# A change to a kernel

A Trainium2 kernel in Tile. Each change is traced through the code before it is run; then its result is given, and at the end why.

## The inputs

From the reference program:

~~~python
D_MODEL = 1024
BATCH = 1
SEQ = 512
DEPTH = 4
N_MIXERS = 4
N_CONV_LAYERS = (DEPTH + 3) // 4
N_HGRN_LAYERS = (DEPTH + 2) // 4
N_MLSTM_LAYERS = (DEPTH + 1) // 4
N_SB_LAYERS = DEPTH // 4
D_FF = 2816
FFN_CONV = 3
CONV_WIDTH = 31
HGRN_EXPAND = 128
HGRN_HEADS = D_MODEL // HGRN_EXPAND
HGRN_FDIM = HGRN_HEADS * HGRN_EXPAND
HGRN_VDIM = D_MODEL // HGRN_HEADS
HGRN_CHUNK = 32
MLSTM_INNER = 2 * D_MODEL
MLSTM_HEADS = 4
MLSTM_HDIM = MLSTM_INNER // MLSTM_HEADS
MLSTM_CONV = 4
MLSTM_QKV_BLOCK = 4
MLSTM_CHUNK = 64
SB_HEADS = 16
SB_HDIM = D_MODEL // SB_HEADS
SB_BLOCK = 128
DN_ALPHA = (2.0 * DEPTH) ** 0.25
DN_BETA = (8.0 * DEPTH) ** -0.25
LN_EPS = 1e-5
RMS_EPS = 1e-6
kernel_name = 'hybrid_interleaved_conditioned_trunk'
~~~

The reference program's inputs, by name, type and shape:

~~~text
x: float32 [1, 512, 1024]
c: float32 [1, 1024]
ada_w: float32 [4, 1024, 6144]
ada_b: float32 [4, 6144]
post_ln_g: float32 [4, 2, 1024]
post_ln_b: float32 [4, 2, 1024]
ffn_w_up: float32 [4, 1024, 5632]
ffn_conv_w: float32 [4, 3, 5632]
ffn_conv_b: float32 [4, 5632]
ffn_w_down: float32 [4, 2816, 1024]
cc_w_pw1: float32 [1, 1024, 2048]
cc_b_pw1: float32 [1, 2048]
cc_dw_w: float32 [1, 31, 1024]
cc_dw_b: float32 [1, 1024]
cc_ln_g: float32 [1, 1024]
cc_ln_b: float32 [1, 1024]
cc_w_pw2: float32 [1, 1024, 1024]
cc_b_pw2: float32 [1, 1024]
hg_lb_logits: float32 [4, 1024]
hg_w_in: float32 [1, 1024, 4096]
hg_norm_g: float32 [1, 128]
hg_w_out: float32 [1, 1024, 1024]
ml_w_up: float32 [1, 1024, 4096]
ml_conv_w: float32 [1, 4, 2048]
ml_conv_b: float32 [1, 2048]
ml_w_q: float32 [1, 512, 4, 4]
ml_w_k: float32 [1, 512, 4, 4]
ml_w_v: float32 [1, 512, 4, 4]
ml_w_gates: float32 [1, 6144, 8]
ml_b_gates: float32 [1, 8]
ml_norm_g: float32 [1, 2048]
ml_skip: float32 [1, 2048]
ml_w_down: float32 [1, 2048, 1024]
sb_w_qkv: float32 [1, 1024, 3072]
sb_w_out: float32 [1, 1024, 1024]
~~~

## The kernel

This version passes the check below. Parts that the changes do not touch are left out, as marked.

~~~python
import math
from contextlib import ExitStack, contextmanager
import numpy as np
import concourse.bass as bass
import concourse.tile as tile
from concourse import mybir
from concourse._compat import with_exitstack
F32 = mybir.dt.float32
F32R = mybir.dt.float32r
AF = mybir.ActivationFunctionType
ALU = mybir.AluOpType
PSUM = bass.MemoryType.PSUM
P = 128
D = 1024
T = 512
KD = D // P
NT = T // P
DEPTH = 4
D_FF = 2816
NF = D_FF // P
ALPHA = (2.0 * DEPTH) ** 0.25
LN_EPS = 1e-5
RMS_EPS = 1e-6
I32 = mybir.dt.int32
CONV_W = 31
CONV_G = 7
CONV_PE = 4 * CONV_G
HC = 32
QKS = 6
STEPS = dict(q0=-1.69, k0=-0.87, z0=-0.6, z1=-0.39, s0=-0.19, w0=0.2, s1=0.3, w1=0.5, m0=1.13)
# ... lines 31 to 36 stand in the diff
FB = 4
WBUFS = 3
TAIL = 3
HEAD = 3
C_CONVW, C_CONVB, C_ADAB, C_PG, C_PB, C_MIX = 0, 132, 176, 224, 240, 256
def pack_up(w):
    k, n = w.shape
    return w.reshape(k // P, P, n // P, P).transpose(2, 1, 0, 3).reshape(n // P, P, (k // P) * P)
def pack_down(w):
    k, n = w.shape
    a = w.reshape(k // (2 * P), 2, P, n // T, T)
    return a.transpose(3, 0, 2, 1, 4).reshape((n // T) * (k // (2 * P)), P, 2 * T)
def cols(v):
    return v.reshape(-1, P).T
def pack(inp):
    a = {k: np.asarray(v) for k, v in inp.items()}
# ... lines 53 to 55 left out
    o["ident"] = np.eye(P, dtype=np.float32)
    for i in range(DEPTH):
        o[f"ada{i}"] = a["ada_w"][i].T.reshape(48, P, D)
        mix = []
# ... lines 60 to 62 left out
        elif i == 1:
            mix = [cols(a["hg_lb_logits"].reshape(-1))]
        elif i == 2:
            mix = [cols(a["ml_conv_w"][0].reshape(-1)), cols(a["ml_conv_b"][0]), cols(a["ml_norm_g"][0]),
                   cols(a["ml_skip"][0])]
        par = np.concatenate(
            [cols(a["ffn_conv_w"][i].reshape(-1)), cols(a["ffn_conv_b"][i]), cols(a["ada_b"][i]),
             cols(a["post_ln_g"][i].reshape(-1)), cols(a["post_ln_b"][i].reshape(-1))] + mix, axis=1)
# ... lines 71 to 90 left out
    p_, f_ = np.arange(P)[:, None], np.arange(P)[None, :]
# ... lines 92 to 115 left out
class Trunk:
    def __init__(self, ctx, tc, ins, out):
        self.ctx, self.tc, self.nc, self.ins, self.out = ctx, tc, tc.nc, ins, out
        nc = self.nc
        E = ctx.enter_context
        self.const = E(tc.tile_pool(name="const", bufs=1))
        self.wp = E(tc.tile_pool(name="wp", bufs=2))
        self.xp = E(tc.tile_pool(name="xp", bufs=1))
        self.sp = E(tc.tile_pool(name="sp", bufs=2))
        self.ps = E(tc.tile_pool(name="ps", bufs=1, space=PSUM))
        self.psum(mm="012345", tr="67")
        self.ident = self.const.tile([P, P], F32, name="ident")
# ... lines 128 to 145 left out
        self.due = None
# ... lines 147 to 149 left out
    def psum(self, **tags):
        self.turn = {tag: [int(b) for b in banks] for tag, banks in tags.items()}
# ... lines 152 to 177 left out
        for _ in range(n):
# ... lines 179 to 184 left out
    def unit(self, w, u, name, gate=None, rowc=None, pool=None, bufs=WBUFS, prio=WPRIO):
        nc = self.nc
        pool = pool or self.wp
        with self.tc.high_priority(offset=prio):
            raw = self.wp.tile([P, D], F32, tag="raw", bufs=3, name=f"r_{name}_{u}")
            nc.sync.dma_start(out=raw, in_=w[u])
            if gate is not None:
                r = raw.rearrange("p (a c) -> p a c", a=2)
                gr = gate.rearrange("p (a c) -> p a c", a=1).broadcast_to([P, 2, T])
                if rowc is None:
                    nc.vector.tensor_tensor(out=r, in0=r, in1=gr, op=ALU.mult)
                else:
                    nc.vector.scalar_tensor_tensor(out=r, in0=r, scalar=rowc, in1=gr, op0=ALU.mult, op1=ALU.mult)
            return self.parts(raw, f"{name}_{u}", pool, bufs)
# ... lines 199 to 206 left out
    def bank(self, name, tag="mm"):
        b = self.turn[tag].pop(0)
        self.turn[tag].append(b)
        return self.ps.tile([P, T], F32, tag=f"bank{b}", name=name)
    @contextmanager
    def together(self, *ready):
        traced = self.nc.cur_bb.bb.instructions
        n = len(traced)
        with self.tc.manual_schedule(engines={mybir.EngineType.PE}), self.tc.high_priority(offset=GPRIO):
            yield
        first = next(z for z in self.nc.cur_bb.bb.instructions[n:] if type(z).__name__ == "InstMatmult")
        for r in ready:
            self.tc.add_manual_dep(first, r.ins.name, mybir.DependencyInfo(mybir.DependencyClass.Sync, mybir.DependencyReason.DATA),
                                   reason="together")
    def trbank(self, name):
        return self.bank(name, "tr")
    def up_mm(self, ps, hl, c0, c1, ks=range(KD)):
        n = 3 * ks[0]
        for k in ks:
            wh, wl = (z[:, k * P:(k + 1) * P] for z in hl)
            for a, b in ((wh, self.hh), (wh, self.hl), (wl, self.hh)):
                self.nc.tensor.matmul(ps[:, c0:c1], a, b[:, k, c0:c1], start=(n == 0), stop=(n == 3 * KD - 1))
                n += 1
    def up_head(self, w, us, name):
        hl = {}
        for u in us:
            hl[u] = self.unit(w, u, name)
            self.pre[u] = self.bank(f"p_{name}_{u}")
            self.up_mm(self.pre[u], hl[u], 0, T // 2)
        for u in us:
            self.up_mm(self.pre[u], hl[u], T // 2, T)
    def up(self, w, u, name, fills=1):
        if u in self.pre:
            ps = self.pre.pop(u)
        else:
            hl = self.unit(w, u, name)
            ps = self.bank(f"p_{name}_{u}")
            self.up_mm(ps, hl, 0, T)
        self.fill(fills)
        return ps
    def ring(self, pool, src, name, keep=False, slots=None):
        nc = self.nc
        memo = {}
        def act(k, h):
            key = k if keep else (k, h)
# ... lines 252 to 258 stand in the diff
                    nc.scalar.copy(ah, src[k])
                    nc.vector.tensor_tensor(out=al, in0=src[k], in1=ah.bitcast(F32), op=ALU.subtract)
                memo[key] = ah, al
            return memo[key]
        return act
    def down(self, w, nk, act, name, halves, evict, head=0, tail=0, gate=None, rowc=None, early=0, turn=None):
        npair = nk // 2
        def load(h, kp):
            return self.unit(w, h * npair + kp, name, None if gate is None else gate[:, h * T:(h + 1) * T], rowc)
        def mm(bank, h, t, kp, hl, first, last):
            for a in range(2):
                ah, al = act(2 * kp + a, h)
                ts_ = slice(t * P, (t + 1) * P)
                wh, wl = (z[:, a * T:(a + 1) * T] for z in hl)
                for n, (l, r) in enumerate(((ah, wh), (al, wh), (ah, wl))):
                    self.nc.tensor.matmul(bank, l[:, ts_], r, start=(kp == first and a == n == 0),
                                          stop=(kp == last and a == 1 and n == 2))
        if early:
            hls = [load(0, kp) for kp in range(early)]
            for t0 in (0, 2):
                banks = [self.bank(f"pe_{name}_{t0 + t}") for t in range(2)]
                for kp in range(early):
                    for t in range(2):
                        mm(banks[t], 0, t0 + t, kp, hls[kp], 0, early - 1)
                for t in range(2):
                    evict(0, t0 + t, banks[t], True)
            self.psum(**turn)
        for h in range(halves):
            banks = [self.bank(f"p_{name}_{h}_{t}") for t in range(NT)]
            k0 = early if h == 0 else 0
            nh = head if h == 0 else 0
            nt = tail if h == halves - 1 else 0
            end = npair - 1
            hls = [load(h, kp) for kp in range(k0, nh)]
            for t0 in (0, 2):
                for kp in range(k0, nh):
                    for t in (t0, t0 + 1):
                        mm(banks[t], h, t, kp, hls[kp], k0, end)
            for kp in range(max(nh, k0), npair - nt):
                hl = load(h, kp)
                for t in range(NT):
                    mm(banks[t], h, t, kp, hl, k0, end)
            hls = [load(h, kp) for kp in range(npair - nt, npair)]
            for t in range(NT):
# ... lines 303 to 308 stand in the diff
        gb = ep.tile([P, D], F32, name=f"gate{i}_{which}")
        if not (which == 1 and i):
            for q in range(2):
                dg = self.sp.tile([P, T], F32, tag="u", bufs=4, name=f"dg{i}_{which}_{q}")
                for j in range(4):
                    nc.vector.tensor_scalar(out=dg[:, j * P:(j + 1) * P], in0=self.ident,
                                            scalar1=gc[:, 4 * q + j:4 * q + j + 1], scalar2=None, op0=ALU.mult)
                ps = self.bank(f"gb{i}_{which}_{q}", tag)
                nc.tensor.matmul(ps, self.onesr.bitcast(F32), dg, start=True, stop=True)
                nc.scalar.copy(gb[:, q * T:(q + 1) * T], ps)
            return gb
        name = f"dg{i}_{which}"
        raw = self.wp.tile([P, D], F32, tag="raw", bufs=3, name=f"r_{name}")
        nc.vector.tensor_tensor(out=raw.rearrange("p (a c) -> p a c", a=KD),
                                in0=self.ident.rearrange("p (a c) -> p a c", a=1).broadcast_to([P, KD, P]),
                                in1=gc[:, 0:KD].rearrange("p (a c) -> p a c", c=1).broadcast_to([P, KD, P]), op=ALU.mult)
        hl = self.parts(raw, name)
        for q in range(2):
            ps = self.bank(f"gb{i}_{which}_{q}", tag)
            for z in range(2):
                nc.tensor.matmul(ps, self.onesr, hl[z][:, q * T:(q + 1) * T], start=(z == 0), stop=(z == 1))
            nc.scalar.copy(gb[:, q * T:(q + 1) * T], ps)
        return gb
    def post_rows(self, i, which, tile):
        nc = self.nc
        rows = []
        for n in ("png", "pnb"):
            r = tile(f"{n}{i}_{which}")
            nc.sync.dma_start(out=r, in_=self.ins[f"{n}{i}"][which:which + 1, :].broadcast_to([P, D]))
            rows.append(r)
        return rows
    def settle(self):
        nc = self.nc
        if self.due is None:
            return
        g, b = self.post_rows(*self.due, lambda n: self.wp.tile([P, D], F32, tag="raw", bufs=3, name=n))
        self.due = None
        for t in range(NT):
            nc.vector.tensor_tensor(out=self.X[t], in0=self.X[t], in1=g, op=ALU.mult)
            nc.vector.tensor_tensor(out=self.X[t], in0=self.X[t], in1=b, op=ALU.add)
    def mod_cols(self, i, which, prev):
        nc = self.nc
        ac = self.adac[i]
        sh = ac[:, (0 if which == 0 else 24):][:, :KD]
        sc = ac[:, (8 if which == 0 else 32):][:, :KD]
# ... lines 354 to 363 left out
    def new_h(self, name):
        self.hh = self.xp.tile([P, KD, T], F32R, tag="hh", name=f"hh_{name}")
        self.hl = self.xp.tile([P, KD, T], F32R, tag="hl", name=f"hl_{name}")
    def make_h(self, n, t, G, B, name):
        nc = self.nc
        ts_ = slice(t * P, (t + 1) * P)
        for q in range(2):
            ps = self.trbank(f"tr_{name}_{t}_{q}")
            for j in range(4):
                k = 4 * q + j
                nc.tensor.transpose(ps[:, j * P:(j + 1) * P], n[:, k * P:(k + 1) * P], self.ident)
            hf = self.sp.tile([P, 4, P], F32, tag="u", bufs=4, name=f"hf_{name}_{t}_{q}")
            for j in range(4):
                k = 4 * q + j
                if q == 0:
                    nc.scalar.activation(out=hf[:, j, :], in_=ps[:, j * P:(j + 1) * P], func=AF.Identity,
                                         scale=G[:, k:k + 1], bias=B[:, k:k + 1])
                else:
                    nc.vector.tensor_scalar(out=hf[:, j, :], in0=ps[:, j * P:(j + 1) * P], scalar1=G[:, k:k + 1],
                                            scalar2=B[:, k:k + 1], op0=ALU.mult, op1=ALU.add)
            hh = self.hh[:, 4 * q:4 * q + 4, ts_]
            nc.scalar.copy(hh, hf)
            (nc.gpsimd if q == 0 else nc.vector).tensor_tensor(out=self.hl[:, 4 * q:4 * q + 4, ts_], in0=hf,
                                                               in1=hh.bitcast(F32), op=ALU.subtract)
    def first_h(self, i, w=None, us=(), name=None):
        nc, tc = self.nc, self.tc
        G, B = self.mod_cols(i, 0, None)
        self.new_h("first")
        with tc.tile_pool(name="start", bufs=1, side="right", reuse_waits="tile") as st:
            hl = []
            for u in us:
                self.pre[u] = self.bank(f"p_{name}_{u}")
            for k in range(KD):
                self.ada_unit(st, 8)
                self.ada_unit(st, 8)
                ps = self.trbank(f"tr_first_{k}")
                for t in range(NT):
                    nc.tensor.transpose(ps[:, t * P:(t + 1) * P], self.X[t][:, k * P:(k + 1) * P], self.ident)
                hf = self.sp.tile([P, T], F32, tag="u", bufs=4, name=f"hf_first_{k}")
                nc.scalar.activation(out=hf, in_=ps, func=AF.Identity, scale=G[:, k:k + 1], bias=B[:, k:k + 1])
                nc.scalar.copy(self.hh[:, k, :], hf)
                nc.vector.tensor_tensor(out=self.hl[:, k, :], in0=hf, in1=self.hh[:, k, :].bitcast(F32), op=ALU.subtract)
                for n in range(min(k, len(us))):
                    self.up_mm(self.pre[us[n]], hl[n], 0, T, [k])
# ... lines 408 to 422 stand in the diff
            nc.vector.tensor_tensor(out=bias, in0=bias, in1=gate, op=ALU.mult)
            for t in range(NT):
                nc.vector.scalar_tensor_tensor(out=self.X[t], in0=self.X[t], scalar=ALPHA, in1=bias, op0=ALU.mult, op1=ALU.add)
            alpha = 1.0
        if nxt is not None:
            G, B = self.mod_cols(nxt[0], nxt[1], (i, which))
        st = {}
        begun = set()
        def evict(h, t, ps, partial=False):
            hs = slice(h * T, (h + 1) * T)
            a = 1.0 if (h, t) in begun else alpha
            if partial:
                begun.add((h, t))
                nc.vector.scalar_tensor_tensor(out=self.X[t][:, hs], in0=self.X[t][:, hs], scalar=a, in1=ps,
                                               op0=ALU.mult, op1=ALU.add)
                return
            if h == 0:
                st[t] = self.sp.tile([P, 2, 6], F32, tag="st", bufs=4, name=f"st_{name}_{t}")
            X = self.X[t]
            nc.vector.scalar_tensor_tensor(out=X[:, hs], in0=X[:, hs], scalar=a, in1=ps, op0=ALU.mult, op1=ALU.add)
            nc.vector.bn_stats(out=st[t][:, h, :], in_=X[:, hs])
            if h == 0:
                return
            mv = self.rstd(st[t], name + str(t))
            if nxt is None:
                for q in range(2):
                    hs = slice(q * T, (q + 1) * T)
                    nc.vector.scalar_tensor_tensor(out=X[:, hs], in0=X[:, hs], scalar=mv[:, 0:1], in1=pg[:, hs],
                                                   op0=ALU.subtract, op1=ALU.mult)
                    nc.vector.scalar_tensor_tensor(out=X[:, hs], in0=X[:, hs], scalar=mv[:, 2:3], in1=pb[:, hs],
                                                   op0=ALU.mult, op1=ALU.add)
                    nc.sync.dma_start(out=self.out[t * P:(t + 1) * P, hs], in_=X[:, hs])
                return
            self.normalise(X, X, mv, split=False)
            if t == 0:
                self.new_h(name)
            self.make_h(X, t, G, B, name)
        return gate, evict
    def rstd(self, st, name):
# ... lines 462 to 464 left out
        nc.vector.tensor_scalar(out=mv[:, 1:2], in0=mv[:, 1:2], scalar1=LN_EPS, scalar2=None, op0=ALU.add)
# ... lines 466 to 478 left out
    def conformer(self, nxt):
        nc, tc, ins = self.nc, self.tc, self.ins
# ... lines 481 to 488 left out
        with tc.tile_pool(name="cf", bufs=1, reuse_waits="tile") as op, ExitStack() as es, \
                tc.tile_pool(name="cd", bufs=1, space=bass.MemoryType.DRAM) as dr:
# ... lines 491 to 494 left out
            cf = es.enter_context(tc.tile_pool(name="cg", bufs=1, reuse_waits="tile"))
# ... lines 496 to 509 left out
            for j in range(KD):
                pa = self.up(ins["pw1"], j, "pw1", fills=1)
                pg = self.up(ins["pw1"], KD + j, "pw1", fills=2)
                sg = self.sp.tile([P, T], F32, tag="u", bufs=4, name=f"sg{j}")
# ... lines 514 to 528 left out
                for g in range(CONV_G):
                    for cb in range(4):
                        nc.tensor.matmul(pc[32 * cb:32 * cb + 32, :], lw[:, g * 4 + cb, :],
                                         R[:, cb, nd + 4 * g:nd + 4 * g + T], start=(g == 0), stop=(g == CONV_G - 1),
                                         tile_position=(0, 32 * cb))
# ... lines 534 to 543 left out
            cf = es.enter_context(tc.tile_pool(name="ch", bufs=1, reuse_waits="tile"))
# ... lines 545 to 548 left out
            us = []
# ... lines 550 to 553 left out
                v = cf.tile([P, T], F32, tag="us", bufs=3, name=f"cs{j}")
                nc.scalar.activation(out=v, in_=ps, func=AF.Silu, scale=lng(j), bias=lnb(j))
                us.append(v)
            bias = cf.tile([P, D], F32, name="bpw2")
            nc.sync.dma_start(out=bias, in_=ins["bpw2"].broadcast_to([P, D]))
            gate, evict = self.sub_end(cf, i, 0, nxt, bias)
            act = self.ring(cf, us, "cu", keep=True)
            self.down(ins["pw2"], KD, act, "pw2", 2, evict, tail=TAIL, gate=gate)
    def hgrn(self, nxt):
        nc, tc, ins = self.nc, self.tc, self.ins
        i = 1
        H = KD
        par = self.par[i]
        with tc.tile_pool(name="hg", bufs=1, reuse_waits="tile") as op, ExitStack() as es:
            og = [op.tile([P, T], F32, name=f"og{k}") for k in range(H)]
            ng = op.tile([P, 1], F32, name="hng")
            nc.sync.dma_start(out=ng, in_=ins["hng"])
            vs = es.enter_context(ExitStack())
            vp = vs.enter_context(tc.tile_pool(name="hv", bufs=1, side="right", reuse_waits="tile"))
            hp = es.enter_context(tc.tile_pool(name="hh", bufs=1, reuse_waits="tile"))
            rst = hp.tile([P, T], F32, name="rst")
            nc.sync.dma_start(out=rst, in_=ins["rst"])
            msk = vp.tile([P, P], I32, name="hmask")
            nc.sync.dma_start(out=msk, in_=ins["hmask"])
            S0 = vp.tile([P, P], F32, name="S0")
            nc.vector.memset(S0, 0.0)
            lg = [par[:, C_MIX + l * H:C_MIX + (l + 1) * H] for l in range(DEPTH)]
            lb = hp.tile([P, 8, H], F32, name="lb")
            mx, sm = lb[:, 4, :], lb[:, 5, :]
# ... lines 583 to 587 left out
            nc.scalar.activation(out=lb[:, 0:DEPTH, :], in_=lb[:, 0:DEPTH, :], func=AF.Exp)
            nc.vector.tensor_tensor(out=sm, in0=lb[:, 0, :], in1=lb[:, 1, :], op=ALU.add)
            for l in range(2, DEPTH):
                nc.vector.tensor_tensor(out=sm, in0=sm, in1=lb[:, l, :], op=ALU.add)
            nc.vector.reciprocal(out=sm, in_=sm)
            for l in range(i + 1):
                nc.vector.tensor_tensor(out=lb[:, l, :], in0=lb[:, l, :], in1=sm, op=ALU.mult)
            cum = lb[:, 6, :]
            nc.vector.tensor_copy(cum, lb[:, 0, :])
            for l in range(1, i + 1):
                nc.vector.tensor_tensor(out=cum, in0=cum, in1=lb[:, l, :], op=ALU.add)
            nc.vector.tensor_tensor(out=cum, in0=cum, in1=lb[:, 0, :], op=ALU.subtract)
            oml = lb[:, 7, :]
            nc.vector.tensor_scalar(out=oml, in0=cum, scalar1=-1.0, scalar2=1.0, op0=ALU.mult, op1=ALU.add)
            v = [[vp.tile([P, T], F32, tag="va", bufs=8, name=f"hv{t}_{h}") for h in range(2)] for t in range(NT)]
            def put_v(h, t, ps):
# ... lines 604 to 623 stand in the diff
                nc.scalar.activation(out=F, in_=F, func=AF.Identity, scale=oml[:, hd:hd + 1], bias=cum[:, hd:hd + 1])
# ... lines 625 to 642 stand in the diff
                bl, br = at(B, HC - 1), at(B, HC // 2 - 1)
                nc.vector.tensor_tensor(out=fl(2), in0=bl, in1=br, op=ALU.subtract)
                nc.vector.tensor_copy(fl(0), br)
                nc.vector.tensor_copy(fl(1), bl)
                nc.scalar.activation(out=ex, in_=ex, func=AF.Exp)
                QP, KP, QD, KD_ = wt("QP", hd), wt("KP", hd), wt("QD", hd), wt("KD", hd)
                nc.vector.tensor_tensor(out=c3(G), in0=c3(B), in1=bc(br), op=ALU.subtract)
                nc.scalar.activation(out=B, in_=G, func=AF.Exp)
                nc.vector.tensor_tensor(out=QP, in0=Q, in1=B, op=ALU.mult)
                nc.scalar.activation(out=F, in_=G, func=AF.Exp, scale=-1.0)
                nc.vector.tensor_tensor(out=KP, in0=K, in1=F, op=ALU.mult)
# ... lines 654 to 661 stand in the diff
                sT = wt("sT", hd)
                nc.vector.tensor_tensor(
                    out=sT.bitcast(I32).rearrange("p (b t) -> p b t", b=NT),
# ... lines 665 to 698 stand in the diff
                nc.vector.tensor_reduce(out=ms[:, 0:4], in_=sq.rearrange("p (b d) -> p b d", b=NT),
                                        axis=mybir.AxisListType.X, op=ALU.add)
# ... lines 701 to 745 stand in the diff
        H, DH, NM = 4, 512, 16
        par = self.par[i]
        cw = lambda tap, m: par[:, C_MIX + tap * NM + m:C_MIX + tap * NM + m + 1]
        cb, ngc, skc = ((lambda m, o=o: par[:, C_MIX + o + m:C_MIX + o + m + 1]) for o in (64, 80, 96))
        offs = [0, 512, 896, 1152]
        with tc.tile_pool(name="mx", bufs=1, reuse_waits="tile") as mp, \
                tc.tile_pool(name="md", bufs=1, space=bass.MemoryType.DRAM) as dr:
            xc = [mp.tile([P, T], F32, name=f"xc{m}") for m in range(NM)]
            with tc.tile_pool(name="ma", bufs=1, reuse_waits="tile") as ap:
                vd = [dr.tile([2, P, D], F32, name=f"mvd{h}") for h in range(H)]
                Sr = [ap.tile([P, 1280], F32, name=f"Sr{h}") for h in range(H)]
                self.psum(mm="012", at="34", sm="5", tr="67")
                self.up_head(ins["mup"], [0, 1, 2], "mup")
                self.turn["mm"] = [0, 1]
                tri = ap.tile([P, P], F32, name="tri")
# ... lines 761 to 770 left out
                pG = self.bank("mgates", "sm")
                cnt = [0] * 4
                def gate_mm(q, w, x):
                    nc.tensor.matmul(pG[32 * q:32 * q + 32, :], w, x, start=(cnt[q] == 0), stop=(cnt[q] == 7),
                                     tile_position=(0, 32 * q))
                    cnt[q] += 1
                def scores(hd, ys):
                    for sb in range(NT):
                        n = T - sb * P
                        ps = self.bank(f"ms{hd}_{sb}", "at")
                        for q in range(4):
                            c = q % 2 * T
                            xh, xl, yh, yl = ys[q // 2]
                            for k, (a, b) in enumerate(((yh, xh), (yh, xl), (yl, xh))):
# ... lines 785 to 790 left out
                gate = self.gate_rows(mp, i, 0)
                for hd in range(H):
# ... lines 793 to 796 left out
                    for q in range(4):
# ... lines 798 to 816 left out
                        qT, kT, B, vT = (bd[:, 32 + z * P:32 + (z + 1) * P] for z in range(4))
# ... lines 818 to 825 left out
                        if q % 2 == 0:
                            ys.append([ap.tile([P, w], F32R, tag=n, bufs=2, name=f"{n}{m}")
                                       for n, w in (("whi", D), ("wlo", D), ("ph", 1280), ("pl", 1280))])
                        xh, xl, yh, yl = (z[:, q % 2 * T:(q % 2 + 1) * T] for z in ys[-1])
                        wh, wl = (z[:, D + q % 2 * P:D + (q % 2 + 1) * P] for z in ys[-1][2:])
# ... lines 831 to 842 left out
                        vs = ap.tile([P, T], F32, tag="y", bufs=4, name=f"mvs{m}")
# ... lines 844 to 886 left out
                for hd in range(H):
# ... lines 888 to 916 left out
                    for t in range(NT):
                        pn = self.bank(f"mn{hd}_{t}", "at")
                        for sb in range(t + 1):
                            o = offs[sb] + (t - sb) * P
                            vh, vl = (z[:, sb % 2 * T:(sb % 2 + 1) * T] for z in vu[sb // 2])
# ... lines 922 to 935 left out
                    for q in range(4):
                        m = 4 * hd + q
                        nc.vector.tensor_scalar(out=xc[m], in0=xc[m], scalar1=skc(m), scalar2=None, op0=ALU.mult)
                        pt = self.trbank(f"mt{m}")
# ... lines 940 to 947 left out
            with tc.tile_pool(name="mb", bufs=1, reuse_waits="tile") as bp:
                self.psum(mm="012345", tr="67")
                gate, evict = self.sub_end(bp, i, 0, nxt, gate=gate)
                self.down(ins["mdn"], NM, self.ring(bp, xc, "mu"), "mdn", 2, evict, tail=TAIL, gate=gate)
    def stick(self, nxt):
        nc, tc, ins = self.nc, self.tc, self.ins
# ... lines 954 to 956 left out
        with tc.tile_pool(name="so", bufs=1, reuse_waits="tile") as op, ExitStack() as es:
            so = []
            kp = es.enter_context(tc.tile_pool(name="sk", bufs=1, reuse_waits="tile"))
            v = [kp.tile([P, D], F32, name=f"sv{t}") for t in range(NT)]
            last = []
# ... lines 962 to 979 left out
            gate = self.gate_rows(op, i, 0, "mm")
            free = [(kp, f"n{j}") for j in range(QKS)] + [(op, f"o{j}") for j in range(2 * KD)]
            def slot(name, keep=False):
                s = next(f for f in free if not keep or f[0] is op)
                free.remove(s)
                z = s[0].tile([P, T], F32R, tag=s[1], name=name)
                z_slot[name] = s
                return z
# ... lines 988 to 1007 left out
            def keys(p):
                ks, kx = ([slot(f"{n}{p}{hh}") for hh in range(2)] for n in ("sk", "sx"))
                pk = self.up(ins["sqk"], KD + p, "sqk")
# ... lines 1011 to 1065 left out
            def mix(p, av):
                po = self.bank(f"so{p}", "z")
                for sb in range(NT):
                    n = T - sb * P
                    for hh in range(2):
                        c = (2 * p + hh) * HD
                        nc.tensor.matmul(po[HD * hh:HD * hh + HD, sb * P:], v[sb][:, c:c + HD], av[hh][:, offs[sb]:offs[sb] + n],
                                         start=(sb == 0), stop=(sb == NT - 1), tile_position=(0, HD * hh))
                so.append([slot(f"so{z}{p}", True) for z in "hl"])
                nc.scalar.copy(so[p][0], po)
                nc.vector.tensor_tensor(out=so[p][1], in0=po, in1=so[p][0].bitcast(F32), op=ALU.subtract)
# ... lines 1077 to 1094 left out
            op = es.enter_context(tc.tile_pool(name="sf", bufs=1, reuse_waits="tile"))
            gate, evict = self.sub_end(op, i, 0, nxt, gate=gate)
            self.down(ins["swo"], KD, lambda k, h: so[k], "swo", 2, evict, tail=TAIL, gate=gate,
                      early=3, turn=dict(mm="012345", tr="67"))
    def ffn(self, i, nxt):
# ... lines 1100 to 1102 left out
        with tc.tile_pool(name=f"g{i}", bufs=1, reuse_waits="tile") as gp:
# ... lines 1104 to 1115 left out
            for j in range(NF):
                pg = self.up(up_w, j, f"f{i}")
                cg = conv(pg, j, "cg")
                pv = self.up(up_w, NF + j, f"f{i}", fills=2 if j < 4 else 1)
# ... lines 1120 to 1124 left out
                if j == NF - 4:
                    gate = self.gate_rows(gp, i, 1)
            self.flush(99, 0)
            self.apool = None
            gate, evict = self.sub_end(gp, i, 1, nxt, gate=gate)
            self.down(dn_w, NF, self.ring(gp, gs, f"gr{i}"), f"d{i}", 2, evict, tail=TAIL, gate=gate)
@with_exitstack
def trunk_kernel(ctx, tc, ins, out, layers=range(DEPTH), parts=("mix", "ffn")):
    k = Trunk(ctx, tc, ins, out)
    todo = [(i, w) for i in layers for w in (0, 1) if ("mix", "ffn")[w] in parts]
    started = set()
    for n, (i, w) in enumerate(todo):
        nxt = todo[n + 1] if n + 1 < len(todo) else None
# ... lines 1138 to 1141 left out
        if n == 0:
# ... lines 1143 to 1146 left out
            else:
                with tc.tile_pool(name="start", bufs=1, reuse_waits="tile") as st:
# ... lines 1149 to 1157 left out
def launch(inputs, **kw):
# ... lines 1159 to 1162 left out
    ins = {k: nc.dram_tensor(f"in_{k}_dram", v.shape, mybir.dt.from_np(v.dtype), kind="ExternalInput").ap()
# ... lines 1164 to 1171 left out
~~~

## The check

Each version is built for the chip and then run in the instruction-level simulator with its race detector on. The run must end, and the outputs must be finite and agree with the reference within bounds. A version can fail by a data race, a semaphore race, a deadlock, NaN or inf, wrong values, a read of memory that it has not written, or a refusal by the build. The simulator fills memory that was never written with NaN and refuses most reads of bytes that still belong to an earlier tile. Tile gives a tile its slot at its first write; tiles of one tag take their slots in the order in which the code first writes them, while other ready work may be reordered; a deadlock over slots is found when the kernel is built. The race detector takes semaphore waits and drains, with what follows from them, as order. Queue order serves between TensorE's matmuls and transposes, except in the row-tile case below; on another engine it does not order a compute instruction's write after an earlier compute instruction's read, whatever the distance. It also counts as data races, when nothing orders them, two engines on one PSUM bank and 32-partition quadrant, reads included; two matmuls from different row tiles of one tiling mode into one bank and quadrant; and two Pool instructions in which different Q7 cores both read or both write the same 16 partitions, the cores being counted from each operand's start partition. A wait on an engine's compute instruction covers its earlier compute instructions. Most reads of SBUF or PSUM bytes last written under another tensor's name are refused, padding included.

## Change 1, to the kernel above

~~~diff
--- before.py
+++ after.py
@@ -31,6 +31,11 @@
 ORD = (0, 1, 3, 2)
 WPRIO = 150
 GPRIO = 40
+HA = (1.5, 1.5, 2.5, 2.5, 3.5, 4.5)
+HB = (2.52, 4.52, 3.52, 5.5, 5.5, 6.5)
+HA_END = (1.5, 1.5, 2.5, 2.5, 3.5, 4.5)
+HB_END = (2.52, 3.52, 3.52, 5.5, 5.5)
+SB = 15
 QB = 3
 ZTB, SPB, SHB, SLB = 4, 2, 1, 1
 CB = 4
@@ -252,7 +257,7 @@
             if key not in memo:
                 with self.tc.high_priority(offset=WPRIO):
                     if slots:
-                        ah, al = slots[2 * k:2 * k + 2]
+                        ah, al = slots(k)
                     else:
                         ah = pool.tile([P, T], F32R, tag="ah", bufs=8, name=f"{name}h{k}_{h}")
                         al = pool.tile([P, T], F32R, tag="al", bufs=8, name=f"{name}l{k}_{h}")
@@ -303,6 +308,37 @@
                 for q, kp in enumerate(range(npair - nt, npair)):
                     mm(banks[t], h, t, kp, hls[q], k0, end)
                 evict(h, t, banks[t])
+    def down_early(self, w, nk, act, name, evict, gate=None, rowc=None, early=3):
+        npair = nk // 2
+        def load(h, kp):
+            return self.unit(w, h * npair + kp, name, None if gate is None else gate[:, h * T:(h + 1) * T], rowc)
+        def mm(bank, h, t, kp, hl, first, last):
+            for a in range(2):
+                ah, al = act(2 * kp + a, h)
+                ts_ = slice(t * P, (t + 1) * P)
+                wh, wl = (z[:, a * T:(a + 1) * T] for z in hl)
+                for n, (l, r) in enumerate(((ah, wh), (al, wh), (ah, wl))):
+                    self.nc.tensor.matmul(bank, l[:, ts_], r, start=(kp == first and a == n == 0),
+                                          stop=(kp == last and a == 1 and n == 2))
+        hls = [load(1, kp) for kp in range(early)]
+        for t in range(NT):
+            bank = self.bank(f"pe_{name}_{t}")
+            for kp in range(early):
+                mm(bank, 1, t, kp, hls[kp], 0, early - 1)
+            evict(1, t, bank, True)
+            yield
+        banks = [self.bank(f"p_{name}_0_{t}") for t in range(NT)]
+        for kp in range(early):
+            hl = load(0, kp)
+            for t in range(NT):
+                mm(banks[t], 0, t, kp, hl, 0, npair - 1)
+        hls = {(h, kp): load(h, kp) for kp in range(early, npair) for h in range(2)}
+        for t in range(NT):
+            for h in range(2):
+                bank = self.bank(f"p_{name}_1_{t}") if h else banks[t]
+                for kp in range(early, npair):
+                    mm(bank, h, t, kp, hls[h, kp], early if h else 0, npair - 1)
+                evict(h, t, bank)
     def gate_rows(self, ep, i, which, tag="tr"):
         nc = self.nc
         gc = self.adac[i][:, (16 if which == 0 else 40):]
@@ -408,15 +444,15 @@
                 if k < len(us):
                     hl.append(self.unit(w, us[k], name, pool=st, bufs=len(us), prio=0))
                     self.up_mm(self.pre[us[k]], hl[k], 0, T, range(k + 1))
-    def sub_end(self, ep, i, which, nxt, bias=None, gate=None):
+    def sub_end(self, ep, i, which, nxt, bias=None, gate=None, due=True):
         nc = self.nc
         name = f"{i}{which}"
-        assert self.due is None
+        assert self.due is None or not due
         if gate is None:
             gate = self.gate_rows(ep, i, which)
         if nxt is None:
             pg, pb = self.post_rows(i, which, lambda n: ep.tile([P, D], F32, name=n))
-        else:
+        elif due:
             self.due = i, which
         alpha = ALPHA
         if bias is not None:
@@ -604,20 +640,21 @@
                 nc.scalar.copy(v[t][h], ps)
             hid = lambda k, h: (self.hh[:, k, :], self.hl[:, k, :])
             self.down(ins["hv"], KD, hid, "hv", 2, put_v, head=HEAD)
-            self.psum(mm="01", sc="2", kv="34", sm="56", kz="7")
-            kz = self.bank("hkz", "kz")
-            nc.vector.memset(kz, 0.0)
+            self.psum(mm="01", sc="2", kv="3456", sm="7")
             def wt(tag, hd, bufs=2):
                 return hp.tile([P, T], F32, tag=tag, bufs=bufs, name=f"{tag}{hd}")
             NC = T // HC
             c3 = lambda ap: ap.rearrange("p (n c) -> p n c", c=HC)
             at = lambda ap, x: c3(ap)[:, :, x:x + 1]
             bc = lambda ap: ap.broadcast_to([P, NC, HC])
-            def project(hd):
+            pj, SG, run = {}, {}, {}
+            def project_q(hd):
                 pq = self.up(ins["hqf"], hd, "hqf", fills=0)
                 E, Q = wt("E", hd, 1), wt("Q", hd, QB)
                 nc.scalar.activation(out=E, in_=pq, func=AF.Sigmoid)
                 nc.vector.tensor_tensor(out=Q, in0=pq, in1=E, op=ALU.mult)
+                pj[hd] = Q,
+            def project_f(hd):
                 pf = self.up(ins["hqf"], H + hd, "hqf", fills=0)
                 F, K, G = wt("F", hd, QB), wt("K", hd, QB), wt("G", hd, QB)
                 nc.scalar.activation(out=F, in_=pf, func=AF.Sigmoid)
@@ -625,18 +662,18 @@
                 nc.scalar.activation(out=K, in_=F, func=AF.Copy, scale=-1.0, bias=1.0)
                 nc.vector.tensor_scalar(out=G, in0=F, scalar1=2.0 ** 60, scalar2=1.0, op0=ALU.mult, op1=ALU.min)
                 nc.vector.tensor_scalar(out=F, in0=F, scalar1=2.0 ** -60, scalar2=None, op0=ALU.max)
-                return Q, F, K, G
+                pj[hd] += F, K, G
             def open_gate(hd):
                 pg = self.up(ins["hg"], hd, "hg", fills=0)
-                SG = vp.tile([P, T], F32, tag="SG", bufs=2, name=f"SG{hd}")
-                act = nc.scalar.activation(out=SG, in_=pg, func=AF.Sigmoid)
-                nc.vector.tensor_tensor(out=SG, in0=pg, in1=SG, op=ALU.mult)
-                return SG, act
+                SG[hd] = vp.tile([P, T], F32, tag="SG", bufs=3, name=f"SG{hd}")
+                act = nc.scalar.activation(out=SG[hd], in_=pg, func=AF.Sigmoid)
+                nc.vector.tensor_tensor(out=SG[hd], in0=pg, in1=SG[hd], op=ALU.mult)
+                return act
             def decay(hd, Q, F, K, G):
                 nc.scalar.activation(out=F, in_=F, func=AF.Ln)
                 nc.scalar.activation(out=G, in_=G, func=AF.Ln)
                 nc.vector.tensor_tensor(out=F, in0=F, in1=G, op=ALU.add)
-                B = wt("B", hd)
+                B = wt("B", hd, 1)
                 nc.vector.tensor_tensor_scan(out=B, data0=rst, data1=F, initial=0.0, op0=ALU.mult, op1=ALU.add)
                 ex = hp.tile([P, 3, NC], F32, tag="ex", bufs=2, name=f"ex{hd}")
                 fl = lambda z: ex[:, z, :].rearrange("p (n c) -> p n c", c=1)
@@ -654,8 +691,14 @@
                 nc.vector.tensor_tensor(out=c3(KD_), in0=c3(KP), in1=bc(fl(2)), op=ALU.mult)
                 nc.vector.tensor_tensor(out=c3(QD), in0=c3(QP), in1=bc(fl(0)), op=ALU.mult)
                 return QP, KP, QD, KD_, ex[:, 1, :]
-            def mix(hd, QP, KP, QD, KD_, dec):
-                pS = self.bank(f"hS{hd}", "sc")
+            def mix(hd, stag, QP, KP, QD, KD_, dec):
+                pk = self.bank(f"hkz{hd}", "sc")
+                for b in range(NT):
+                    nc.tensor.transpose(pk[:, b * P:(b + 1) * P], KD_[:, b * P:(b + 1) * P], self.ident)
+                kt = wt("kt", hd, 1)
+                nc.scalar.copy(kt, pk)
+                yield
+                pS = self.bank(f"hS{hd}", stag)
                 for b in range(NT):
                     bs = slice(b * P, (b + 1) * P)
                     nc.tensor.matmul(pS[:, bs], KP[:, bs], QP[:, bs], start=True, stop=True)
@@ -665,34 +708,31 @@
                     in0=pS.bitcast(I32).rearrange("p (b t) -> p b t", b=NT),
                     in1=msk.rearrange("p (b t) -> p b t", b=1).broadcast_to([P, NT, P]), op=ALU.bitwise_and)
                 vh = [v[b][hd // 4][:, (hd % 4) * P:(hd % 4 + 1) * P] for b in range(NT)]
+                yield
+                pv = [self.bank(f"hkv{hd}_{r}", "kv") for r in range(4)]
+                for b in range(NT):
+                    bs = slice(b * P, (b + 1) * P)
+                    for r in range(4):
+                        if 4 * b + r < NC - 1:
+                            rs = slice(32 * r, 32 * r + 32)
+                            nc.tensor.matmul(pv[r][:, bs], kt[rs, bs], vh[b][rs, :], start=True, stop=True,
+                                             tile_position=(32 * r, 0))
+                Ss = [S0]
+                for n in range(NC - 1):
+                    Sn = hp.tile([P, P], F32, tag="S", bufs=SB, name=f"S{hd}_{n}")
+                    nc.vector.scalar_tensor_tensor(out=Sn, in0=Ss[n], scalar=dec[:, n:n + 1],
+                                                   in1=pv[n % 4][:, n // 4 * P:(n // 4 + 1) * P], op0=ALU.mult, op1=ALU.add)
+                    Ss.append(Sn)
+                yield
                 po = self.bank(f"ho{hd}", "sm")
                 for b in range(NT):
                     bs = slice(b * P, (b + 1) * P)
                     nc.tensor.matmul(po[:, bs], sT[:, bs], vh[b], start=(b == 0), stop=False)
-                S = S0
-                for b in range(NT):
-                    for r in range(4):
-                        n = 4 * b + r
-                        nc.tensor.matmul(kz[32 * r:32 * r + 32, r * P:(r + 1) * P], KD_[:, n * HC:(n + 1) * HC], self.ident,
-                                         start=True, stop=True, tile_position=(0, 32 * r))
-                    kt = wt("kt", f"{hd}_{b}")
-                    nc.scalar.copy(kt, kz)
-                    pv = self.bank(f"hkv{hd}_{b}", "kv")
-                    for r in range(4):
-                        nc.tensor.matmul(pv[:, r * P:(r + 1) * P], kt[:, r * P:(r + 1) * P], vh[b], start=True, stop=True)
-                    Ss = []
-                    for r in range(4):
-                        n = 4 * b + r
-                        Ss.append(S)
-                        if n < NC - 1:
-                            Sn = hp.tile([P, P], F32, tag="S", bufs=9, name=f"S{hd}_{n}")
-                            nc.vector.scalar_tensor_tensor(out=Sn, in0=S, scalar=dec[:, n:n + 1], in1=pv[:, r * P:(r + 1) * P],
-                                                           op0=ALU.mult, op1=ALU.add)
-                            S = Sn
-                    for r in range(4):
-                        n = 4 * b + r
-                        nc.tensor.matmul(po[32 * r:32 * r + 32, b * P:(b + 1) * P], QD[:, n * HC:(n + 1) * HC], Ss[r],
-                                         start=False, stop=(b == NT - 1), tile_position=(0, 32 * r))
+                yield
+                for n in range(NC):
+                    b, r = divmod(n, 4)
+                    nc.tensor.matmul(po[32 * r:32 * r + 32, b * P:(b + 1) * P], QD[:, n * HC:(n + 1) * HC], Ss[n],
+                                     start=False, stop=(b == NT - 1), tile_position=(0, 32 * r))
                 sq = wt("sT", f"sq{hd}")
                 nc.scalar.activation(out=sq, in_=po, func=AF.Square)
                 ms = hp.tile([P, 8], F32, tag="ms", bufs=2, name=f"ms{hd}")
@@ -701,45 +741,54 @@
                 nc.vector.tensor_scalar(out=ms[:, 0:4], in0=ms[:, 0:4], scalar1=1.0 / P, scalar2=RMS_EPS,
                                         op0=ALU.mult, op1=ALU.add)
                 nc.gpsimd.tensor_tensor(out=ms[:, 4:8], in0=ms[:, 0:4], in1=self.mhalf[:, 0:4], op=ALU.pow)
-                ob = wt("ob", hd, 2)
+                ob = wt("ob", hd, 1)
                 for b in range(NT):
                     nc.scalar.mul(ob[:, b * P:(b + 1) * P], po[:, b * P:(b + 1) * P], ms[:, 4 + b:5 + b])
-                return ob
-            def close(hd, ob, SG):
+                yield
                 pt = self.bank(f"hot{hd}", "sc")
                 for b in range(NT):
                     nc.tensor.transpose(pt[:, b * P:(b + 1) * P], ob[:, b * P:(b + 1) * P], self.ident)
-                nc.vector.tensor_tensor(out=og[hd], in0=pt, in1=SG, op=ALU.mult)
-            gate = self.gate_rows(op, i, 0, "mm")
-            for pr in range(H // 2):
-                heads = (2 * pr, 2 * pr + 1)
-                last = pr == H // 2 - 1
-                pj, sg = [], []
-                for hd in heads:
-                    pj.append(project(hd))
-                    if not last:
-                        sg.append(open_gate(hd))
-                if not last:
-                    with tc.issue_after(sg[-1][1].ins):
+                nc.vector.tensor_tensor(out=og[hd], in0=pt, in1=SG[hd], op=ALU.mult)
+                yield
+            def decays(pr, act):
+                if act is not None:
+                    with tc.issue_after(act.ins):
                         nc.scalar.preload_act_table_set("natural_log_exp_and_others")
-                dk = [decay(hd, *p) for hd, p in zip(heads, pj)]
-                obs = []
-                for n, hd in enumerate(heads):
-                    obs.append(mix(hd, *dk[n]))
-                    if not last:
-                        close(hd, obs[n], sg[n][0])
+                for hd in (2 * pr, 2 * pr + 1):
+                    run[hd] = mix(hd, "sc" if hd == H - 1 else "sm", *decay(hd, *pj.pop(hd)))
                 if pr == 1:
                     self.settle()
-                if last:
-                    for n, hd in enumerate(heads):
-                        close(hd, obs[n], open_gate(hd)[0])
-            vs.close()
-            rp = es.enter_context(tc.tile_pool(name="hr", bufs=1, side="right", reuse_waits="tile"))
-            gate, evict = self.sub_end(rp, i, 0, nxt, gate=gate)
-            free = [(tag, QB) for _ in range(QB) for tag in "QFKG"] + [("B", 2), ("B", 2), ("QP", 2), ("QP", 2)]
-            slot = lambda tag, n, name: hp.tile([P, T], F32R, tag=tag, bufs=n, name=name)
-            self.down(ins["hwo"], KD, self.ring(None, og, "ho", keep=True, slots=[slot(*f, f"hos{z}") for z, f in enumerate(free)]),
-                      "hwo", 2, evict, tail=TAIL, gate=gate, rowc=ng, early=3, turn=dict(mm="012345", tr="67"))
+            gate, evict = self.sub_end(op, i, 0, nxt, gate=self.gate_rows(op, i, 0, "mm"), due=False)
+            free = [(tag, QB) for _ in range(QB) for tag in "QFKG"] + [("QP", 2), ("QP", 2), ("KP", 2), ("KP", 2)]
+            slot = lambda k: [hp.tile([P, T], F32R, tag=tag, bufs=n, name=f"hos{k}{tag}") for tag, n in free[2 * k:2 * k + 2]]
+            dn = self.down_early(ins["hwo"], KD, self.ring(None, og, "ho", keep=True, slots=slot), "hwo", evict,
+                                 gate=gate, rowc=ng, early=3)
+            todo = []
+            last = {}
+            for pr in range(H // 2):
+                a, b = 2 * pr, 2 * pr + 1
+                end = pr == H // 2 - 1
+                us = [(project_q, a), (project_f, a), (open_gate, a), (project_q, b), (project_f, b), (open_gate, b)]
+                if end:
+                    us = us[:2] + us[3:5] + [us[2], us[5]]
+                for z, (fn, hd) in enumerate(us):
+                    todo.append((6 * pr + z, lambda fn=fn, hd=hd: last.update(x=fn(hd))))
+                d = 6 * pr + (4 if end else 6)
+                todo.append((d - 0.1, lambda pr=pr, end=end: decays(pr, None if end else last["x"])))
+                for hd, ts_ in ((a, HA_END if end else HA), (b, HB_END if end else HB)):
+                    for z, t in enumerate(ts_):
+                        todo.append((d + t + 0.001 * z, lambda hd=hd: next(run[hd])))
+            for t in range(NT):
+                todo.append((6 * H // 2 + t, lambda: next(dn)))
+            todo.sort(key=lambda x: x[0])
+            with tc.manual_schedule(engines={mybir.EngineType.PE}):
+                for _, fn in todo:
+                    fn()
+            self.due = i, 0
+            next(run[H - 1])
+            self.psum(mm="345601", tr="27")
+            for _ in dn:
+                pass
     def mlstm(self, nxt):
         nc, tc, ins = self.nc, self.tc, self.ins
         i = 2
~~~

### Trace

1. The diff, hunk by hunk.
 - Constants: HA, HB, HA_END and HB_END (step times) and SB = 15 (bufs of tag "S").
 - `ring`: `slots` becomes a callable, and tiles are made when `act` first meets k.
 - `down_early`: a new generator. It puts half 1 of the early pairs in "mm" banks, then yields per t, then does the rest.
 - `sub_end`: gains `due`.
 - hgrn banks: mm 0,1; sc 2; kv 3,4,5,6; sm 7. The kz bank and its memset go.
 - `project` splits in two, SG gets 3 bufs in dict `SG`, and B gets 1 buf.
 - `mix`: becomes a generator. It has a full 128x128 transpose of KD_, row-tiled kt matmuls into pv[0..3], 15 S tiles, and the close folded in.
 - Driver: a sorted `todo` under PE manual order, then `next(run[H - 1])`, new psum turns, and the rest of dn. The "hr" pool and `vs.close()` go.

2. Row tiles. `kt[rs, bs]` and `vh[b][rs, :]` start at partition 32r, with `tile_position=(32 * r, 0)`. Could two row tiles meet in one bank? Each head pops four from kv="3456", so the turn returns to 3 and pv[r] is always bank 3+r. One row tile per bank satisfies the Trainium skill's PSUM page, by which different row tiles cannot access the same PSUM bank at the same time. Index check: n = 4b+r is read at `pv[n % 4][:, n // 4 * P:...]`, and n = 15 is neither written nor read. Each matmul has start=True over its own columns, and nothing accumulates, so clearing the bank's bits loses no data. Closed.

3. The po group. Four matmuls use `start=(b == 0)`: b = 0 clears the bank's bits and writes columns 0-127, and b = 1..3 find clear bits and overwrite. The QD matmuls then add in column tiles. Ss has 16 entries for n = 0..15. Closed by `Ss = [S0]` plus 15 appends.

4. Yields in `mix`: after kt, sT, the S chain, the po start, ob, and the close. That is six. HA and HB give six calls each. HB_END gives five, and `next(run[H - 1])` supplies the sixth. HB lists 4.52 before 3.52, but each entry only calls next, so the sort gives calls at 2.52, 3.522, 4.521, 5.503, 5.504 and 6.505. Counts close.

5. Slots of the shared tags, in traced order relative to d.
 - S (15): head a's chain is at 2.502 and its QD reads at 3.504. Head b's chain is at 4.521. At the end, a's reads are at 25.504 and b's chain at 25.522. No chain precedes its predecessor's release.
 - kt (1): a's read at 2.502 comes before b's write at 2.52, and at the end 24.502 comes before 24.52.
 - Bank 7: a's pS at 1.501, a's po from 2.503 to 3.504, b's pS at 3.522, b's po at 5.503. In the overlap, head 6's pS is at 23.501, head 5's po at 23.503 and 23.504, and head 6's po at 24.503. Head 7's pS takes "sc". These are sequential uses.
 - SG (3): SG7 at 23 needs SG4, closed at 18+4.505 = 22.505. Fine.
 - QD (2): decay(7) is traced at 21.9 while QD5 is read at 23.504. The write of QD7 waits, but it is not on PE and head 5's work does not depend on it. Only PE is in manual order, so other ready Vector work can pass. No cycle is visible.

6. hos tiles. k = 0..5 take Q,F / K,G in turn, three of each tag, matching QB = 3. k = 6 takes QP,QP and k = 7 takes KP,KP. Tags Q,F,K,G were last written for heads 5, 6 and 7, whose readers are in decay, traced by 21.9. k = 6 and 7 are met only after the loop. Closed.

7. `sub_end` earlier with due=False. The assert passes whatever `self.due` is, and settle runs in decays(1) at 11.9, before any X update at 24. `self.due = i, 0` is set after the loop. With `nxt` set, no row tile is allocated in `op` by `sub_end`. `begun` holds (1, t), so the later h = 1 eviction scales by 1.0 and h = 0 by ALPHA. mod_cols' body is left out. Values close.

8. Final banks. mm="345601": half 0 takes 3,4,5,6. Half 1 takes 0, 1, 3, 4 for t = 0..3. Bank 3 is reused at t = 2, after t = 0 was evicted. tr="27" is used only after head 7's close. No deadlock.

9. Question: does `down_early` read `og` only after its writers? H is 8, so the dn calls are at `6 * H // 2 + t` = 24, 25, 26, 27. The first call runs, for t = 0, kp = 0, 1, 2 and a = 0, 1, so `act(2 * kp + a, h)` meets k = 0..5. On a memo miss it issues `nc.scalar.copy(ah, src[k])`, where src is og. It needs og[0..5] at time 24.

10. Writers of og: `nc.vector.tensor_tensor(out=og[hd], in0=pt, in1=SG[hd], op=ALU.mult)`, in the sixth segment.
 - pr 0 (d = 6): heads 0 and 1 at 10.505 and 12.505.
 - pr 1 (d = 12): heads 2 and 3 at 16.505 and 18.505.
 - pr 2 is not the last pair, so d = 6*2+6 = 18. Head 4 closes at 22.505, and head 5 at 18+6.505 = 24.505.
 Thus head 5's close sorts after the dn call at 24. At that call head 5 has made five steps (20.52, 21.522, 22.521, 23.503, 23.504).

11. Could anything restore the order? `todo.sort(key=lambda x: x[0])` fixes trace order, and 24 < 24.505. A dependency goes from an earlier traced write to a later read. For og[5] the read is traced first, so the later write becomes a write after that read. The only other mention of og[5] is `op.tile([P, T], F32, name=f"og{k}")`, which writes nothing. The memo also keeps this copy (`keep=True`), so all four t would use it. The read therefore takes bytes that nobody wrote under og5's name, on every schedule. The second read, in the `al` subtract, has the same fault.

12. Forecast. The row-tile banks, slot rotation and X bookkeeping close. The certain fault is the copy of og[5] at time 24, ahead of its only write at 24.505. It should surface as a read of a tile never written. Less likely, it appears as a build refusal because the tile has no slot at that read, or as NaN if the bytes were let through.

Verdict before the run: it reads memory that it has not written, or goes out of bounds (chance of passing: 4 in 100).

### Result

The version read memory that it had not written, or went out of bounds.

~~~text
RuntimeError: Attempt to read data for sbuf tensor og5_4737 (id: 680) accessed memory that's potentially conflicting with
  - g0_5_1842 (line 1153, id: 248)
~~~

## Trying a fix

Steps 9 to 11 found this: og5_4737 (id: 680) is `og[5]`, read before its only write, where bytes of g0_5_1842 (line 1153, id: 248) still lie. The generator's first call must follow 24.505; moving all four calls leaves every head's steps in place.

~~~diff
--- before.py
+++ after.py
@@ -780,5 +780,5 @@
                         todo.append((d + t + 0.001 * z, lambda hd=hd: next(run[hd])))
             for t in range(NT):
-                todo.append((6 * H // 2 + t, lambda: next(dn)))
+                todo.append((6 * H // 2 + t + 0.6, lambda: next(dn)))
             todo.sort(key=lambda x: x[0])
             with tc.manual_schedule(engines={mybir.EngineType.PE}):
~~~

The calls sort at 24.6, 25.6, 26.6 and 27.6, so the first read of `og[5]` follows its write, and `og[6]` and `og[7]` are read only after the loop. No tile, bank or count changes, and no `up` lies after 23 to compete for banks 0 and 1. The new matrix order could still expose a slot deadlock, and a race or wrong value later in the kernel may have been hidden. Passing is likelier than not. Chance of passing: 80 in 100.

The patched version passed the check.

The run confirms that the traced order was the fault and that no later one stood behind it in the simulator; the patched version was not run on a chip. The patch cures the fault. It gives up the early half-1 matmuls between head 5's fifth step and head 6's third, and puts the last early call behind head 7's fifth step. A last entry of `HB` below 5.995 is another place to mend, untested here.

## Why change 1 failed

The deciding rule comes from the code's sort and the message: `todo.sort(key=lambda x: x[0])` sets the order in which the code is traced, and in straight code, outside Tile's own loops, Tile by itself makes a read wait only for a write traced before it. In the kernel before the change `self.down` was called after every `close`, so each `og` tile was written first. A chip's output would be wrong as well (inferred, not run): the operands for k = 5 are made from stale bytes, and `keep=True` reuses them for both halves.

The trace in hindsight. The forecast was right, and steps 9 to 11 decided it. Step 5's "No cycle is visible" leaned on how the builder schedules Vector work; both the failing and the patched version were built, so no slot deadlock arose. Step 7 left the body of `mod_cols` open; the failing run does not test it, and the patched version passed with the early `sub_end` kept. Step 12 also weighed a build refusal and NaN; the message settles on a refused read.

To carry over. When a change orders producers and consumers by sorted step times, compute for each early consumer call every index it reads and the time of that index's last producing step, including producers from a previous pair that run past its end.
